# A change to a kernel

A Trainium2 kernel in raw Bass. Each change is traced through the code before it is run; then its result is given, and at the end why.

## The inputs

From the reference program:

~~~python
D_MODEL = 1024
BATCH = 1
SEQ = 256
DEPTH = 1
NSA_WIDTH = D_MODEL // 2
POOL_WIDTH = D_MODEL // 4
SGU_WIDTH = D_MODEL // 4
MIX_WIDTH = NSA_WIDTH + POOL_WIDTH + SGU_WIDTH
NSA_HEADS = 8
NSA_KV_GROUPS = 2
HEADS_PER_GROUP = NSA_HEADS // NSA_KV_GROUPS
HEAD_DIM = NSA_WIDTH // NSA_HEADS
KV_WIDTH = NSA_KV_GROUPS * HEAD_DIM
GATE_WIDTH = NSA_HEADS * 3
CMP_STRIDE = 16
CMP_LEN = 2 * CMP_STRIDE
CMP_HIDDEN = 2 * HEAD_DIM
SEL_BLOCK = 64
SEL_TOPK = 16
N_LOCAL_SEL = 2
SEL_RATIO = SEL_BLOCK // CMP_STRIDE
SEL_AGG = (1.0, 2.0, 2.0, 2.0, 1.0)
FORCE_SCORE = 1e9
WINDOW = 512
Q_BLOCK = 128
REL_BUCKETS = 32
REL_MAX_DIST = 1024
POOL_WINDOWS = (2, 4, 8, 16)
POOL_GROUPS = len(POOL_WINDOWS)
POOL_CH = POOL_WIDTH // POOL_GROUPS
SGU_GROUPS = 4
SGU_CH = SGU_WIDTH // SGU_GROUPS
SGU_CHUNK = 128
IN_WIDTHS = (NSA_WIDTH, KV_WIDTH, KV_WIDTH, KV_WIDTH, KV_WIDTH, KV_WIDTH, KV_WIDTH,
             GATE_WIDTH, POOL_WIDTH, SGU_WIDTH, SGU_WIDTH)
MEM_LEN = 256
def setup_inputs(seed=0):
    out = dict(first_inputs(seed))
    for name, value in second_inputs(seed + 1).items():
        if name != "x":
            out[name + "_2"] = value
    return out
def setup_inputs(seed=0):
    import zlib
    import numpy as np
    out = dict(_drawn_inputs(seed))
    spreads = {}
    factors = {'cmp_b1': 8.0,
     'cmp_b2': 8.0,
     'sgu_norm_b': 8.0,
     'conv_b': 6.794,
     'norm_mix_2': 5.807,
     'gdn_norm_2': 8.0,
     'dsa_q_norm_2': 8.0,
     'dsa_k_norm_2': 8.0,
     'conv_dw_b_2': 8.0,
     'conv_ln_g_2': 64.0,
     'conv_ln_b_2': 43.938,
     'norm_mem_2': 8.0,
     'norm_cross_2': 8.0,
     'xa_q_norm_2': 8.0,
     'xa_k_norm_2': 8.0,
     'norm_mlp_2': 15.185}
    for name, (base, spread) in spreads.items():
        noise = np.random.default_rng([zlib.crc32(name.encode()), seed]).standard_normal(out[name].shape)
        drawn = base * np.exp(spread * noise) if base else spread * noise
        out[name] = __import__('jax').numpy.asarray(drawn.astype(out[name].dtype))
    for name, factor in factors.items():
        out[name] = (out[name] * factor).astype(out[name].dtype)
    return out
~~~

## The kernel

This version passes the check below. Parts that the changes do not touch are left out, as marked.

~~~python
from contextlib import ExitStack
import numpy as np
import concourse.bass as bass
from concourse import mybir
F32 = mybir.dt.float32
F32R = mybir.dt.float32r
ALU = mybir.AluOpType
ACT = mybir.ActivationFunctionType
AX = mybir.AxisListType.X
P = 128
SEQ = 256
TT = SEQ // P
D = 1024
KD = D // P
# ... lines 15 to 23 left out
CMP_LEN = 32
# ... lines 25 to 38 left out
DSA_TOPK = 64
# ... lines 40 to 65 left out
CON, NCON = columns([
# ... lines 67 to 71 left out
CON_FIRST = CON["root_bias"][1]
PAR_FIRST = PAR["gains"][1]
EPS_VALUES = [EPS, 64 * EPS, P * EPS, 0, 0, 0, 0, 0]
GAIN = {n: i for i, n in enumerate(["mix", "memkv", "mem", "ffn", "mix2", "mem2", "cross", "mlp"])}
# ... lines 76 to 124 left out
MIX_ORDER = (2, 3, 0, 1)
TOPK_ROUNDS = DSA_TOPK // 8
MLP_LAG = 2
MEM_DIM = D // MEM_HEADS
STATS = [(n, t) for n in ("mix", "memkv", "out_post", "mem", "mem2", "wo_post", "ffn", "down_post", "mix2", "cross", "mlp") for t in range(TT)] + [
# ... lines 130 to 134 left out
        tiles.extend(("normT", stage, t, half) for t in range(TT) for half in range(2))
# ... lines 136 to 160 left out
    tiles.extend(("up", j) for j in range(FFN_PAIRS))
# ... lines 162 to 168 left out
    tiles.extend((("kk", 0), ("kk", 1), ("qk", 0), ("qk", 1), ("ln_var",)))
# ... lines 170 to 188 left out
    tiles.extend((("xq", 0), ("xq_head", 2), ("xs", 0, 0), ("xs", 1, 0), ("xq", 1)))
# ... lines 190 to 212 left out
    for product in ("mv", "o", "out", "wo", "down", "il", "ga", "row_l", "row_d", "ln_mean", "kA", "dl", "vA", "dpT", "out2",
                    "xq_sums", "xwo", "m2"):
        fills += [(product, i) for i in range(1 if product == "ln_mean" else 2 if product in pairs else 4)]
    return tiles, units, fills
def block_kernel(nc, a, out):
    ctx = ExitStack()
    with ctx:
# ... lines 220 to 225 left out
        with nc.sbuf_tensor("x_normed", [P, TT, D], F32) as xn:
            pass
        xn_split = ctx.enter_context(nc.sbuf_tensor("x_normed_split", [P, TT * D], F32R))
        hT = sb("hT", [P, KD, SEQ])
        mixT = sb("mixT", [P, KD, SEQ])
        par = sb("par", [P, NPAR])
        con = sb("con", [P, NCON])
# ... lines 233 to 236 left out
        with nc.sbuf_tensor("arena", [P, ARENA], F32) as arena:
# ... lines 238 to 267 left out
        gains = parc("gains").rearrange("p (s k) -> p s k", k=KD)
# ... lines 269 to 272 left out
        tile_full = sem("tile_full")
        tile_read = [sem(f"tile_read{b}") for b in range(NB)]
        acc_full = sem("acc_full")
        acc_read = sem("acc_read")
        unit_loaded = [sem(f"unit_loaded{s}") for s in range(RING)]
        unit_spent = sem("unit_spent")
        def bank(name):
            return banks[TILE[name] % NB]
        def full(name):
            return tile_full, TILE[name] + 1
        def drained(name):
            return tile_read[TILE[name] % NB], TILE[name] // NB + 1
        def reader(name):
            return tile_read[TILE[name] % NB]
        def acc(name):
            return accs[FILL[name] % 4]
        def acc_filled(name):
            return acc_full, FILL[name] + 1
# ... lines 291 to 317 left out
        def low_there(name):
            return low_drains[name]() if name in low_drains else (acts_low, LOWS[name] + 1)
        last_down = SPLIT[("down", FFN_PAIRS // 2 - 1)]
        def upto(name):
            return sum(u in SPLIT for u in units[:UNIT[name] + 1]) - 1
# ... lines 323 to 330 left out
        def loaded(name):
            return unit_loaded[UNIT[name] % RING], 16 * (UNIT[name] // RING + 1)
# ... lines 333 to 335 left out
        first_consts_in = sem("first_consts_in")
# ... lines 337 to 344 left out
        rstd_ready = sem("rstd_ready")
        normed = sem("x_normed_ready")
# ... lines 347 to 428 left out
        norm_target = {"mem": cut(24576, KD, SEQ), "mem2": mixT}
# ... lines 430 to 528 left out
        STATI = {n: i for i, n in enumerate(STATS)}
        def stat(name, j=0):
            c = 2 * STATI[name] + j
            return stats[:, c:c + 1]
        hT_free = {"mix": None, "memkv": full(("gates_parts",)), "mem": acc_filled(("mv", 3)), "mem2": acc_filled(("out", 3)), "ffn": full(("mk", 3)),
# ... lines 534 to 547 left out
        for u in units:
            if u in LAST_OF_UNIT:
                continue
            product = u[0]
# ... lines 552 to 565 left out
        def source(u):
# ... lines 567 to 598 left out
            return (2, D), rows(a[{"out2": "w_out2", "xwo": "xa_wo", "m2": "mlp_w2"}[kind]], i)
        block = ctx.enter_context(nc.Block())
        @block.sync
        def _(sp):
            def load(u):
                i = UNIT[u]
                if i >= RING:
                    held = units[i - RING]
                    sp.wait_ge(*((low_ready, SPLIT[held] + 1) if held in SPLIT else LAST_OF_UNIT[held]))
                shape, src = source(u)
# ... lines 609 to 615 stand in the diff
            sp.dma_start(hots[0:REL_BUCKETS + 1, :], a["hots"]).then_inc(hots_in, 16)
            sp.dma_start(par[:, PAR_FIRST:], a["params"][:, PAR_FIRST:]).then_inc(params_in, 16)
            for u in units[2:4]:
                load(u)
            sp.dma_start(con[:, CON_FIRST:], a["consts"][:, CON_FIRST:]).then_inc(consts_in, 16)
            for u in units[4:]:
                load(u)
            for t in range(TT):
                for half in range(2):
                    sp.wait_ge(*acc_drained(("m2", 2 * t + half)))
                    sp.dma_start(out[P * t:P * t + P, 512 * half:512 * half + 512], x[:, t, 512 * half:512 * half + 512]
                                 ).then_inc(out_done, 16)
            sp.wait_ge(out_done, 16 * 2 * TT)
        @block.gpsimd
        def _(pool):
# ... lines 631 to 635 left out
            def rstd(name, halves, n=D):
                pool.wait_ge(squares, STATI[name] + 1)
# ... lines 638 to 640 left out
                pool.tensor_tensor(stat(name), stat(name), conc("neg_half")[:, 0:1], ALU.pow).then_inc(rstd_ready, 1)
# ... lines 642 to 646 left out
            pool.wait_ge(first_consts_in, 16)
# ... lines 648 to 696 left out
            def conv_taps(first, end):
                for w in range(first, end):
                    term = conv_term[w % 2]
                    link(pool.tensor_scalar(term, y_pad[:, 1, w:w + SEQ], dw[:, 1, w:w + 1], None, ALU.mult))
                    ins = pool.tensor_tensor(conv_y[:, 1, :], conv_y[:, 1, :], term, ALU.add)
                    if w == CONV_TAPS - 1:
                        ins.then_inc(conv_out, 1)
                    else:
                        link(ins)
# ... lines 706 to 736 left out
            pool.wait_ge(*acc_filled(("dl", 3)))
# ... lines 738 to 748 left out
        def _(act):
# ... lines 750 to 754 left out
            def square(name, views):
                if STATI[name]:
                    act.wait_ge(squares, STATI[name])
# ... lines 758 to 771 left out
            def high_parts(last):
                while split_done[0] < min(last + 1, len(split_units)):
                    i = split_done[0]
                    u = split_units[i]
                    act.wait_ge(*loaded(u))
                    if held_before[u] is not None:
                        act.wait_ge(*LAST_OF_UNIT[held_before[u]])
                    act.activation(slot_of(u)[:, 0, :], weights(u, 2048), ACT.Copy).then_inc(high_ready, 1)
                    split_done[0] += 1
            def high_rows(stage):
                for t in range(TT):
                    for half in range(2):
                        act.wait_ge(*drained(("normT", stage, t, half)))
# ... lines 785 to 790 stand in the diff
            high_parts(upto("q0"))
            high_rows("mix")
            high_parts(upto("kcvc"))
            def halves(name):
                return bank(name)[:, :].rearrange("p (c t) -> p c t", c=2)
            for i in range(2):
                name = (f"q{i}",)
                drain(name, qT[:, 2 * i:2 * i + 2, :], halves(name), scale=DK ** -0.5).then_inc(reader(name), 1)
                high_parts(upto("kskw") + i)
            drain(("kcvc",), kcvcT, halves(("kcvc",))).then_inc(reader(("kcvc",)), 1)
            act.wait_ge(*full(("normT", "mix", 1, 1)))
            act.dma_start(xn[:, :, :], a["mem"].rearrange("(t p) d -> p t d", p=P)).then_inc(mem_in, 16)
# ... lines 803 to 856 left out
            for t in range(TT):
                for half in range(2):
                    f = ("mv", 2 * t + half)
                    act.wait_ge(*acc_filled(f))
                    act.activation(vm[:, t, 512 * half:512 * half + 512], acc(f)[:, :], ACT.Copy).then_inc(acc_read, 1)
            def high_mix(product, c, src, ready=None):
                if ready is not None:
                    act.wait_ge(*ready)
                act.activation(mix_part(product, 0, c), src, ACT.Copy).then_inc(acts_high, 1)
            high_parts(upto(("out", MIX_ORDER[1])))
# ... lines 867 to 869 left out
                high_mix("out", c, mixT[:, 2 * c:2 * c + 2, :])
            for c in MIX_ORDER[2:]:
# ... lines 872 to 881 stand in the diff
                    square((stage, t), [x[:, t, :]])
            post_squares("out", "out_post")
# ... lines 884 to 886 left out
            act.wait_ge(*full(("normT", "mem", 1, 1)))
            act.dma_start(xn[:, :, :], a["mem2"].rearrange("(t p) d -> p t d", p=P)).then_inc(mem2_in, 16)
            drain_keys(3)
            high_parts(upto(("mq", 2)))
            def drain_queries(c):
                drain(("mq", c), qmT[:, 2 * c:2 * c + 2, :], halves(("mq", c)), scale=MEM_DIM ** -0.5).then_inc(reader(("mq", c)), 1)
            for c in range(3):
# ... lines 894 to 901 left out
                elif c == 1:
                    high_parts(upto(("wo", 0)))
                    for t in range(TT):
                        act.wait_ge(rstd_ready, STATI[("mem2", t)] + 1)
                        act.activation(xn[:, t, :], xn[:, t, :], ACT.Copy, scale=stat(("mem2", t))).then_inc(normed, 1)
            for hp in range(2):
                if hp:
                    high_parts(upto(("wo", 2)))
                    drain_queries(3)
                for t in range(TT):
# ... lines 912 to 914 left out
                        ins = act.activation(mprobs[t][:, h, :], bank(("ms", t, hp))[:, SEQ * j:SEQ * j + SEQ], ACT.Exp,
                                             bias=msoft[:, t, 0, h:h + 1], accum_out=msoft[:, t, 1, h:h + 1])
# ... lines 917 to 924 stand in the diff
            drain_cross_keys(0)
            high_rows("ffn")
# ... lines 927 to 929 left out
            def last_tap(j):
                name = ("up", j)
# ... lines 932 to 938 left out
            def gate_gelu(j):
                act.wait_ge(*drained(("up", j)))
# ... lines 941 to 1117 left out
            def squares_of_sum(product, stage):
                for t in range(TT):
                    act.wait_ge(*acc_drained((product, 2 * t + 1)))
# ... lines 1121 to 1150 left out
            for j in range(MLP_UNITS):
# ... lines 1152 to 1156 left out
                if j >= 3:
                    act.wait_ge(unit_spent, SPENT[("m2", j - 3)])
# ... lines 1159 to 1162 left out
        def _(dve):
# ... lines 1164 to 1168 left out
            def scale_rows(stage, src):
                for t in range(TT):
                    dve.wait_ge(rstd_ready, STATI[(stage, t)] + 1)
                    dve.tensor_scalar(xn[:, t, :], src(t), stat((stage, t)), None, ALU.mult).then_inc(normed, 1)
            def low_rows(stage, t, half):
                high, low = act_s[stage]
                at = slice(4 * half, 4 * half + 4), slice(P * t, P * t + P)
# ... lines 1176 to 1198 stand in the diff
                    dve.wait_ge(*free)
                pieces = [(t, half) for t in range(TT) for half in range(2)]
                for t, half in pieces:
                    name = ("normT", stage, t, half)
                    dve.wait_ge(*full(name))
                    g = gains[:, GAIN[stage], 4 * half:4 * half + 4].unsqueeze(2).broadcast_to([P, 4, P])
                    dve.tensor_tensor(to[:, 4 * half:4 * half + 4, P * t:P * t + P],
# ... lines 1206 to 1211 left out
            def low_parts(last):
                while split_done[0] < min(last + 1, len(split_units)):
                    i = split_done[0]
                    dve.wait_ge(high_ready, i + 1)
                    slot = slot_of(split_units[i])
                    dve.tensor_tensor(slot[:, 1, :], weights(split_units[i], 2048), slot[:, 0, :], ALU.subtract
                                      ).then_inc(low_ready, 1)
                    split_done[0] += 1
# ... lines 1220 to 1243 left out
            for t in range(TT):
                first = P * t + P - CMP_LEN
# ... lines 1246 to 1248 left out
            def score_heads(t, first, end):
                n = P * (t + 1)
                for h in HEAD_ORDER[first:end]:
                    f = ("s", t, h)
                    dve.wait_ge(*acc_filled(f))
# ... lines 1254 to 1260 left out
            def compressed_scores(t):
# ... lines 1262 to 1272 left out
                dve.tensor_tensor(cmp_p[:, t, :, 0:NCMP], cmp_p[:, t, :, 0:NCMP],
                                  soft[:, t, 0, :, 0:1].broadcast_to([P, HEADS, NCMP]), ALU.add).then_inc(neg_max, 1)
# ... lines 1275 to 1284 left out
            for t in range(TT):
                dve.wait_ge(*drained(("v",)))
                link(dve.bn_stats(v_moments[:, t, :], v_g[:, t, :]))
                dve.bn_aggr(stats[:, 2 * STATI[("sgu", t)]:2 * STATI[("sgu", t)] + 2], v_moments[:, t, :]).then_inc(sgu_stat, 1)
# ... lines 1289 to 1304 left out
            dve.tensor_tensor(mixT[:, 4:6, :], bank(name)[:, :].rearrange("p (c t) -> p c t", c=2),
                              parc("pool_scale").unsqueeze(2).broadcast_to([P, 2, SEQ]), ALU.mult).then_inc(reader(name), 1)
# ... lines 1307 to 1317 left out
            for t in range(TT):
                dve.wait_ge(exped, (HEADS + 1) * (t + 1))
                den = soft[:, t, 1, :, 0:3]
                link(dve.tensor_reduce(soft[:, t, 1, :, 0], cmp_p[:, t, :, 0:NCMP], AX, ALU.add))
# ... lines 1322 to 1324 left out
                dve.tensor_tensor(cmp_p[:, t, :, 0:NCMP], cmp_p[:, t, :, 0:NCMP],
                                  den[:, :, 0:1].broadcast_to([P, HEADS, NCMP]), ALU.mult).then_inc(weighed, 1)
                for h in range(HEADS):
                    dve.tensor_tensor(probs[t][h], probs[t][h],
# ... lines 1329 to 1335 stand in the diff
                dve.wait_ge(*full(name))
                dve.tensor_copy(cmp_pT[:, :, P * t:P * t + P], bank(name)[:, 0:SEQ].rearrange("p (g t) -> p g t", g=GROUPS)
                                ).then_inc(reader(name), 1)
            def low_mix(product, c, src):
                dve.wait_ge(*high_there(("mix", product, c)))
                return dve.tensor_tensor(mix_part(product, 1, c), src, mix_part(product, 0, c), ALU.subtract)
            for h in range(HEADS):
# ... lines 1343 to 1349 left out
                elif h == 6:
                    dve.wait_ge(*acc_filled(("o", 0)))
                for t in range(TT):
                    name = ("pT", t, h)
                    n = t + 1
                    dve.wait_ge(*full(name))
# ... lines 1356 to 1364 stand in the diff
                        dve.scalar_tensor_tensor(out=xn[:, t, c], in0=acc((product, 2 * t + half))[:, :],
                                                 scalar=stat((stage, t)), in1=post_gain[:, c], op0=ALU.mult,
                                                 op1=ALU.mult).then_inc(acc_read, 1)
                    dve.wait_ge(*acc_drained((product, 2 * t + 1)))
                    dve.tensor_tensor(x[:, t, :], x[:, t, :], xn[:, t, :], ALU.add).then_inc(x_done, 1)
                    dve.wait_ge(x_done, 2 * (n_gain - 1) + t + 1)
            for c in MIX_ORDER[2:]:
                low_mix("out", c, acc(("o", c))[:, :].rearrange("p (c t) -> p c t", c=2)).then_inc(acc_read, 1)
            low_parts(upto(("mq", 1)))
            post_norm("out", "out_post", 1)
# ... lines 1375 to 1384 left out
            def memory_weights(hp):
                for t in range(TT):
# ... lines 1387 to 1389 left out
                    dve.tensor_tensor(mprobs[t][:, 2 * hp:2 * hp + 2, :], mprobs[t][:, 2 * hp:2 * hp + 2, :],
                                      den.unsqueeze(2).broadcast_to([P, 2, SEQ]), ALU.mult).then_inc(weighed, 1)
# ... lines 1392 to 1397 left out
            def memory_lows(c):
                low_mix("wo", c, bank(("mo", c))[:, :].rearrange("p (c t) -> p c t", c=2)).then_inc(reader(("mo", c)), 1)
            memory_maxima(0)
            memory_weights(0)
            low_parts(upto(("wo", 1)))
# ... lines 1403 to 1408 left out
            memory_lows(1)
            memory_turned(1, 1)
# ... lines 1411 to 1418 stand in the diff
                name = ("up", j)
                dve.wait_ge(tap2, j + 1)
                for s in (1, 2):
                    for g in range(2):
                        c = conv[j % 3][:, g, s:SEQ]
                        ins = dve.scalar_tensor_tensor(out=c, in0=bank(name)[:, SEQ * g:SEQ * g + SEQ - s],
                                                       scalar=cw[:, j, g, 2 - s:3 - s], in1=c, op0=ALU.mult, op1=ALU.add)
# ... lines 1426 to 1456 left out
            def conv_taps(first, end):
                y = conv_y[:, 0, :]
                for w in range(first, min(end, CONV_TAPS)):
                    src = y_pad[:, 0, w:w + SEQ]
                    if w == 0:
                        ins = dve.tensor_scalar(y, src, dw[:, 0, 0:1], parc("dw_b")[:, 0:1], ALU.mult, ALU.add)
                    else:
                        ins = dve.scalar_tensor_tensor(out=y, in0=src, scalar=dw[:, 0, w:w + 1], in1=y, op0=ALU.mult,
                                                       op1=ALU.add)
                    if w == CONV_TAPS - 1:
# ... lines 1467 to 1475 stand in the diff
            conv_taps(18, 27)
            gconv = parc("gdn_conv").rearrange("p (c w) -> p c w", w=4)
# ... lines 1478 to 1522 left out
            def topk_rounds(t, n):
                if rounds_done[t] == 0:
                    dve.wait_ge(idx_causal, t + 1)
                for _ in range(n):
                    rounds_done[t] += 1
                    link(dve.max(top8[:, t, :], idx_score[t]))
                    ins = dve.match_replace(out=idx_score[t], in_to_replace=top8[:, t, :], in_values=idx_score[t],
                                            imm_value=PICKED)
                    if rounds_done[t] == TOPK_ROUNDS:
                        ins.then_inc(picked, 1)
                    else:
                        link(ins)
# ... lines 1535 to 1552 left out
            for i in range(4):
                f = ("row_l", i)
                dve.wait_ge(*acc_filled(f))
                dve.tensor_tensor(qkv[:, 2 * i:2 * i + 2, :], qkv[:, 2 * i:2 * i + 2, :],
                                  acc(f)[:, :].rearrange("p (c t) -> p c t", c=2), ALU.mult).then_inc(acc_read, 1)
            for i, (raw, n, gain) in enumerate(((dqT, 2, "dq_norm"), (dkT, 1, "dk_norm"))):
                f = ("row_d", i)
                dve.wait_ge(*acc_filled(f))
                out = raw.rearrange("p c t -> p (c t)") if n == 2 else raw
                dve.scalar_tensor_tensor(out=out, in0=out, scalar=parc(gain), in1=acc(f)[:, 0:SEQ * n], op0=ALU.mult,
                                         op1=ALU.mult).then_inc(acc_read, 1)
            dve.wait_ge(*acc_drained(("row_l", 3)))
            for i in range(2):
                name = ("br", i)
                dve.wait_ge(*full(name))
# ... lines 1568 to 1574 stand in the diff
                ins = dve.scalar_tensor_tensor(out=conv_y[:, c, :], in0=acc(f)[:, 0:SEQ], scalar=-1.0 / SEQ, in1=conv_y[:, c, :],
                                               op0=ALU.mult, op1=ALU.add)
            ins.then_inc(acc_read, 1)
            def heads(name):
                return bank(name)[:, :].rearrange("p (h d) -> p h d", h=GDN_HEADS)
            def acc_heads(f):
                return acc(f)[:, :].rearrange("p (h d) -> p h d", h=GDN_HEADS)
            def col(t, kind):
                return gate_cols[:, t, kind, :].unsqueeze(2).broadcast_to([P, GDN_HEADS, P])
            def blocks_of(name):
                return bank(name)[:, 0:SEQ].rearrange("p (h i) -> p h i", h=GDN_HEADS)
            for kind in ("kk", "qk"):
                for t in range(TT):
                    name = (kind, t)
                    dve.wait_ge(*full(name))
# ... lines 1590 to 1596 stand in the diff
                dve.wait_ge(*acc_filled(f))
                dve.tensor_tensor(bke[t], acc_heads(f), col(t, 1), ALU.mult)
                dve.tensor_tensor(kdec[t], acc_heads(f), col(t, 2), ALU.mult).then_inc(acc_read, 1)
            def values_by_token(t):
                f = ("vA", t)
                dve.wait_ge(*acc_filled(f))
                dve.tensor_tensor(bv[t], acc_heads(f), col(t, 0), ALU.mult).then_inc(acc_read, 1)
            def conv_scaled():
                dve.wait_ge(*drained(("ln_var",)))
                link(dve.reciprocal(conv_sq[:, 0, :], conv_sq[:, 0, :]))
                dve.tensor_tensor(conv_y, conv_y, conv_sq[:, 0:1, :].broadcast_to([P, 2, SEQ]), ALU.mult).then_inc(conv_norm, 1)
            def sparse_maxima(t):
                dve.wait_ge(dmask_ready, t + 1)
                for par in range(2):
                    f = ("dl", 2 * t + par)
                    n = P * (t + 1)
                    dve.wait_ge(*acc_filled(f))
# ... lines 1614 to 1619 left out
                    ins.then_inc(acc_read, 1)
# ... lines 1621 to 1626 left out
            def sparse_turned(t):
                for par in range(2):
                    f = ("dpT", 2 * t + par)
                    n = t + 1
                    dve.wait_ge(*acc_filled(f))
                    dve.tensor_copy(dprobsT[par][:, :, 0:n, P * t:P * t + P],
                                    acc(f)[:, 0:SEQ * n].rearrange("p (j s t) -> p j s t", j=2, s=n)
                                    ).then_inc(acc_read, 1)
# ... lines 1635 to 1641 left out
            def signed(level):
                for t in range(TT):
                    name = ("y", level, t)
                    dve.wait_ge(*full(name))
                    dve.tensor_tensor(step_s[level % 2][t], blocks_of(name),
# ... lines 1647 to 1652 stand in the diff
            conv_scaled()
            sparse_maxima(0)
# ... lines 1655 to 1660 left out
            low_parts(upto(("out2", MIX_ORDER[0])))
# ... lines 1662 to 1675 left out
            for n in range(NCHUNK):
# ... lines 1677 to 1681 left out
                else:
# ... lines 1683 to 1685 left out
                    dve.scalar_tensor_tensor(out=v_new[r, :, :], in0=heads(name)[r, :, :], scalar=-1.0, in1=u_n[t][r, :, :],
                                             op0=ALU.mult, op1=ALU.add).then_inc(reader(name), 1)
# ... lines 1688 to 1701 left out
                if n == 1:
                    for c in MIX_ORDER[:2]:
                        low_mix("out2", c, mixT[:, 2 * c:2 * c + 2, :]).then_inc(acts_low, 1)
# ... lines 1705 to 1717 left out
                dve.tensor_tensor(mixT[:, 2 * i:2 * i + 2, :], zT[:, 2 * i:2 * i + 2, :],
                                  bank(name)[:, :].rearrange("p (c t) -> p c t", c=2), ALU.mult).then_inc(reader(name), 1)
# ... lines 1720 to 1734 stand in the diff
                dve.tensor_scalar(xq_root[:, hp], acc(("xq_sums", hp))[:, 0:4].rearrange("p (t j) -> p t j", t=TT),
                                  P * EPS, None, ALU.add).then_inc(acc_read, 1)
# ... lines 1737 to 1745 left out
            def cross_weights(t, hp):
# ... lines 1747 to 1749 left out
                dve.tensor_tensor(xprobs[t][:, 2 * hp:2 * hp + 2, :], xprobs[t][:, 2 * hp:2 * hp + 2, :],
                                  den.unsqueeze(2).broadcast_to([P, 2, SEQ]), ALU.mult).then_inc(x_weighed, 1)
# ... lines 1752 to 1756 left out
            def cross_lows(c):
                low_mix("xwo", c, bank(("xo", c))[:, :].rearrange("p (c t) -> p c t", c=2)).then_inc(reader(("xo", c)), 1)
# ... lines 1759 to 1769 left out
            cross_weights(1, 1)
            cross_turned(1, 1)
# ... lines 1772 to 1779 stand in the diff
                dve.wait_ge(*drained(("m1", j)))
                link(dve.tensor_tensor(relu2[j % 2], relu_h[j % 2], relu_h[j % 2], ALU.mult))
                dve.wait_ge(relu_high, j + 1)
# ... lines 1783 to 1789 stand in the diff
                i = TILE[name]
                if i >= NB:
                    pe.wait_ge(tile_read[i % NB], i // NB)
                return banks[i % NB]
            def keep_clock_up(ps, steps):
                for _ in range(steps):
                    pe.matmul(ps[:, :], ident, con[:, 0:512], start=True, stop=True)
            def rows_T(stage, first, t):
                pe.wait_ge(normed, first + t + 1)
                for half in range(2):
                    ps = open_tile(("normT", stage, t, half))
                    for k in range(4):
                        c = P * (4 * half + k)
                        ins = pe.transpose(ps[:, P * k:P * k + P], xn[:, t, c:c + P], ident)
                    ins.then_inc(tile_full, 1)
# ... lines 1805 to 1807 left out
            def rows_there(stage, t):
                for half in range(2):
                    pe.wait_ge(*drained(("normT", stage, t, half)))
            def drained_norm(stage):
                for t in range(TT):
                    for half in range(2):
                        pe.wait_ge(*drained(("normT", stage, t, half)))
            def column_parts(name, unit):
                ps = open_tile(name)
                pe.wait_ge(*loaded(unit))
# ... lines 1818 to 1824 left out
            def token_tile_of_pair(ps, unit, t, c):
                w = weights(unit, KD, 256)
                for k in range(KD):
                    ins = pe.matmul(ps[:, SEQ * c + P * t:SEQ * c + P * t + P], w[:, k, P * c:P * c + P],
                                    hT[:, k, P * t:P * t + P], start=(k == 0), stop=(k == KD - 1))
                return ins
            def pair_by_token_tile(name, unit, stage):
                ps = open_tile(name)
                pe.wait_ge(*loaded(unit))
# ... lines 1834 to 1838 left out
            def norm_and_pair(stage, first, name):
                rows_T(stage, first, 0)
                keep_clock_up(open_tile(("normT", stage, 1, 0)), 1)
                ps = open_tile(name)
                pe.wait_ge(*loaded(name))
                rows_there(stage, 0)
                token_tile_of_pair(ps, name, 0, 0)
                rows_T(stage, first, 1)
                token_tile_of_pair(ps, name, 0, 1)
                rows_there(stage, 1)
                for c in range(2):
                    ins = token_tile_of_pair(ps, name, 1, c)
                ins.then_inc(tile_full, 1)
# ... lines 1852 to 1869 left out
            def cross_values(t, ps, steps):
                for i in steps:
                    if i % 4 == 0:
                        pe.wait_ge(*loaded(("xv", i // 4)))
# ... lines 1874 to 1918 left out
            def split_product_unit(unit, first, last, lhs):
                pe.wait_ge(low_ready, SPLIT[unit] + 1)
                w = split_weights(unit, 2, D)
                for kk in range(2):
                    for t in range(TT):
                        for half in range(2):
                            ins = split_matmul(acc((unit[0], 2 * t + half))[:, :], lambda p: lhs(p, kk, t),
                                               lambda p: w[:, p, kk, 512 * half:512 * half + 512], first and kk == 0,
                                               last and kk == 1)
                            if last and kk == 1:
# ... lines 1929 to 1935 stand in the diff
                            if ready is not None:
                                pe.wait_ge(*ready(n))
                            pe.wait_ge(low_ready, SPLIT[unit] + 1)
# ... lines 1939 to 1944 stand in the diff
                                                   first and n == 0 and kk == 0, last and kk == 1)
                                if last and kk == 1:
                                    ins.then_inc(acc_full, 1)
                        if t == TT - 1 and not last:
                            ins.then_inc(unit_spent, 1)
            def split_product(name, order):
                open_product(name)
                for n, c in enumerate(order[:-2]):
                    pe.wait_ge(*low_there(("mix", name, c)))
                    split_product_unit((name, c), n == 0, False,
                                       lambda p, kk, t: act_s[name][p][:, 2 * c + kk, P * t:P * t + P])
                pair = order[-2:]
# ... lines 1957 to 1959 left out
            def rows_split(stage):
                pe.wait_ge(*low_there(("rows", stage, TT - 1, 1)))
            def open_product(product):
                if FILL[(product, 0)]:
                    pe.wait_ge(acc_read, FILL[(product, 0)])
            pe.wait_ge(first_consts_in, 16)
# ... lines 1966 to 1987 left out
            def score_pair(t, i):
                n = P * (t + 1)
                for h in HEAD_ORDER[2 * i:2 * i + 2]:
                    f = ("s", t, h)
                    if FILL[f] >= 4:
                        pe.wait_ge(acc_read, FILL[f] - 3)
                    pe.matmul(acc(f)[:, 0:2 * n].rearrange("p (j s) -> p j s", j=2), qT[head_rows(h), h % HG, P * t:P * t + P],
                              keysT[head_rows(h), :, 0:n], start=True, stop=True).then_inc(acc_full, 1)
            def compress_blocks():
                ps = open_tile(("cmp_parts",))
                pe.wait_ge(blocks_ready, 1)
                for kv, u in enumerate(("cmp_w1k", "cmp_w1v")):
                    pe.wait_ge(*loaded(u))
# ... lines 2001 to 2097 left out
            def attend(c):
# ... lines 2099 to 2104 left out
                pair = (2 * c, 2 * c + 1)
# ... lines 2106 to 2128 left out
            early, pair = MIX_ORDER[:2], MIX_ORDER[2:]
# ... lines 2130 to 2523 left out
                ins.then_inc(tile_full, 1)
            out2_part(len(out2_steps))
# ... lines 2526 to 2533 stand in the diff
                for t in range(TT):
# ... lines 2535 to 2565 left out
            pe.wait_ge(low_ready, SPLIT[("xq", 1)] + 1)
# ... lines 2567 to 2569 left out
            pe.wait_ge(*acc_drained(("out2", 3)))
            pe.wait_ge(*drained(("xq", 0)))
# ... lines 2572 to 2577 left out
            pe.wait_ge(*drained(("xq", 1)))
# ... lines 2579 to 2585 left out
                return split_steps(("xwo", c), c == 0, c == 1,
                                   lambda p, kk, t: act_s["xwo"][p][:, 2 * c + kk, P * t:P * t + P], steps)
# ... lines 2588 to 2590 left out
            pe.wait_ge(*low_there(("mix", "xwo", 0)))
            pe.wait_ge(low_ready, SPLIT[("xwo", 0)] + 1)
# ... lines 2593 to 2696 left out
~~~

## The check

Each version is built for the chip and then run in the instruction-level simulator with its race detector on. The run must end, and the outputs must be finite and agree with the reference within bounds. A version can fail by a data race, a semaphore race, a deadlock, NaN or inf, wrong values, a read of memory that it has not written, or a refusal by the build. The simulator fills memory that was never written with NaN and refuses most reads of bytes that still belong to an earlier tile. The race detector takes semaphore waits and drains, with what follows from them, as order. Queue order serves between TensorE's matmuls and transposes, except in the row-tile case below; on another engine it does not order a compute instruction's write after an earlier compute instruction's read, whatever the distance. It also counts as data races, when nothing orders them, two engines on one PSUM bank and 32-partition quadrant, reads included; two matmuls from different row tiles of one tiling mode into one bank and quadrant; and two Pool instructions in which different Q7 cores both read or both write the same 16 partitions, the cores being counted from each operand's start partition. A wait on an engine's compute instruction covers its earlier compute instructions. Most reads of SBUF or PSUM bytes last written under another tensor's name are refused, padding included.

## Change 1, to the kernel above

~~~diff
--- before.py
+++ after.py
@@ -609,7 +609,6 @@
                 sp.dma_start(weights(u, *shape), src).then_inc(unit_loaded[i % RING], 16)
             sp.dma_start(x[:, 0, :], a["x"][0:P, :]).then_inc(x_in[0], 16)
             sp.dma_start(x[:, 1, :], a["x"][P:2 * P, :]).then_inc(x_in[1], 16)
-            sp.dma_start(con[:, 0:CON_FIRST], a["consts"][:, 0:CON_FIRST]).then_inc(first_consts_in, 16)
             sp.dma_start(par[:, 0:PAR_FIRST], a["params"][:, 0:PAR_FIRST]).then_inc(first_params_in, 16)
             for u in units[:2]:
                 load(u)
@@ -785,6 +784,7 @@
                         act.activation(act_s[stage][0][:, 4 * half:4 * half + 4, P * t:P * t + P],
                                        norm_target.get(stage, hT)[:, 4 * half:4 * half + 4, P * t:P * t + P], ACT.Copy
                                        ).then_inc(acts_high, 1)
+            act.dma_start(con[:, 0:CON_FIRST], a["consts"][:, 0:CON_FIRST]).then_inc(first_consts_in, 16)
             for t in range(TT):
                 act.wait_ge(x_in[t], 16)
                 square(("mix", t), [x[:, t, :]])
@@ -872,10 +872,12 @@
                 act.wait_ge(*acc_filled(("o", 1)))
                 high_mix("out", c, acc(("o", c))[:, :].rearrange("p (c t) -> p c t", c=2))
             high_parts(upto(("mq", 1)))
-            def post_squares(product, stage):
+            def post_squares(product, stage, between=None):
                 for t in range(TT):
                     act.wait_ge(*acc_filled((product, 2 * t + 1)))
                     square((stage, t), [acc((product, 2 * t + half))[:, :] for half in range(2)])
+                    if t == 0 and between is not None:
+                        between()
             def next_squares(stage, n_updates):
                 for t in range(TT):
                     act.wait_ge(x_done, n_updates + t + 1)
@@ -917,8 +919,7 @@
                     ins.then_inc(reader(("ms", t, hp)), 1)
             for c in range(4):
                 high_mix("wo", c, halves(("mo", c)), full(("mo", c)))
-            high_parts(upto(("up", 1)))
-            post_squares("wo", "wo_post")
+            post_squares("wo", "wo_post", lambda: high_parts(upto(("up", 1))))
             next_squares("ffn", 2)
             def drain_cross_keys(c):
                 drain(("xk", c), xkT[:, 2 * c:2 * c + 2, :], halves(("xk", c))).then_inc(reader(("xk", c)), 1)
@@ -1176,23 +1177,29 @@
                 dve.wait_ge(*high_there(("rows", stage, t, half)))
                 dve.tensor_tensor(low[:, *at], norm_target.get(stage, hT)[:, *at], high[:, *at], ALU.subtract
                                   ).then_inc(acts_low, 1)
+            def scale_tile(stage, t):
+                dve.wait_ge(rstd_ready, STATI[(stage, t)] + 1)
+                dve.tensor_scalar(xn[:, t, :], x[:, t, :], stat((stage, t)), None, ALU.mult).then_inc(normed, 1)
+            def turned_tile(stage, t):
+                to = norm_target.get(stage, hT)
+                for half in range(2):
+                    name = ("normT", stage, t, half)
+                    dve.wait_ge(*full(name))
+                    g = gains[:, GAIN[stage], 4 * half:4 * half + 4].unsqueeze(2).broadcast_to([P, 4, P])
+                    dve.tensor_tensor(to[:, 4 * half:4 * half + 4, P * t:P * t + P],
+                                      bank(name)[:, :].rearrange("p (k t) -> p k t", k=4), g,
+                                      ALU.mult).then_inc(reader(name), 1)
+            def low_rows_of(stage):
+                for t in range(TT):
+                    for half in range(2):
+                        low_rows(stage, t, half)
             def norm_by_token_tile(stage):
-                to = norm_target.get(stage, hT)
                 if hT_free[stage] is not None:
                     dve.wait_ge(*hT_free[stage])
                 for t in range(TT):
-                    dve.wait_ge(rstd_ready, STATI[(stage, t)] + 1)
-                    dve.tensor_scalar(xn[:, t, :], x[:, t, :], stat((stage, t)), None, ALU.mult).then_inc(normed, 1)
-                    for half in range(2):
-                        name = ("normT", stage, t, half)
-                        dve.wait_ge(*full(name))
-                        g = gains[:, GAIN[stage], 4 * half:4 * half + 4].unsqueeze(2).broadcast_to([P, 4, P])
-                        dve.tensor_tensor(to[:, 4 * half:4 * half + 4, P * t:P * t + P],
-                                          bank(name)[:, :].rearrange("p (k t) -> p k t", k=4), g,
-                                          ALU.mult).then_inc(reader(name), 1)
-                for t in range(TT):
-                    for half in range(2):
-                        low_rows(stage, t, half)
+                    scale_tile(stage, t)
+                    turned_tile(stage, t)
+                low_rows_of(stage)
             def drain_norm(stage):
                 free, to = hT_free[stage], norm_target.get(stage, hT)
                 if free is not None:
@@ -1329,7 +1336,7 @@
                                       den[:, h, 1:3].unsqueeze(2).broadcast_to([P, 2, P * (t + 1)]), ALU.mult
                                       ).then_inc(weighed, 1)
                     if h % 4 == 3:
-                        low_parts(upto(("mv", 0)) + 2 * t + h // 4)
+                        low_parts(min(upto(("mv", 1)) + 2 * t + h // 4, upto(("mv", 3))))
             low_parts(upto(("mv", 3)))
             for t in range(TT):
                 name = ("cmp_pT", t)
@@ -1356,9 +1363,11 @@
                     dve.tensor_copy(probsT[h % 4][:, :, 0:n, P * t:P * t + P],
                                     bank(name)[:, 0:SEQ * n].rearrange("p (j s t) -> p j s t", j=2, s=n)
                                     ).then_inc(reader(name), 1)
-            def post_norm(product, stage, n_gain):
+            def post_norm(product, stage, n_gain, between=None):
                 dve.wait_ge(gain_in, 16 * n_gain)
                 for t in range(TT):
+                    if t and between is not None:
+                        between()
                     dve.wait_ge(rstd_ready, STATI[(stage, t)] + 1)
                     for half in range(2):
                         c = slice(512 * half, 512 * half + 512)
@@ -1411,8 +1420,8 @@
             low_parts(upto(("wo", 2)))
             for c in range(2, 4):
                 memory_lows(c)
-            low_parts(upto(("up", 1)))
-            post_norm("wo", "wo_post", 2)
+            low_parts(upto(("up", 0)))
+            post_norm("wo", "wo_post", 2, lambda: low_parts(upto(("up", 1))))
             norm_by_token_tile("ffn")
             cw = parc("conv_w").rearrange("p (j g w) -> p j g w", g=2, w=3)
             def taps(j):
@@ -1467,9 +1476,9 @@
                         ins.then_inc(conv_out_low, 1)
                     else:
                         link(ins)
-            conv_taps(0, 5)
+            conv_taps(0, 2)
             low_parts(upto("ck"))
-            conv_taps(5, 11)
+            conv_taps(2, 11)
             low_parts(upto(("qkv", 0)))
             conv_taps(11, 18)
             low_parts(upto(("qkv", 1)))
@@ -1568,7 +1577,7 @@
                 dve.tensor_tensor(kbT[:, 2 * i:2 * i + 2, :], bank(name)[:, :].rearrange("p (c t) -> p c t", c=2),
                                   kT2[:, 2 * i:2 * i + 2, :], ALU.mult).then_inc(reader(name), 1)
             topk_rounds(0, TOPK_ROUNDS - 7)
-            topk_rounds(1, 3)
+            topk_rounds(1, 5)
             f = ("ln_mean", 0)
             dve.wait_ge(*acc_filled(f))
             for c in range(2):
@@ -1590,7 +1599,7 @@
                     dve.wait_ge(*acc_drained(("ga", t)))
                     dve.tensor_tensor(pair_of[t][:, :, 0, :] if kind == "kk" else qkT[t], blocks_of(name), gamma[t], ALU.mult
                                       ).then_inc(reader(name), 1)
-            topk_rounds(1, TOPK_ROUNDS - 3)
+            topk_rounds(1, 2)
             def keys_by_token(t):
                 f = ("kA", t)
                 dve.wait_ge(*drained(("cols",)))
@@ -1647,6 +1656,7 @@
                                       signs[:, level, :].unsqueeze(1).broadcast_to([P, GDN_HEADS, CHUNK]), ALU.mult
                                       ).then_inc(reader(name), 1)
             signed(0)
+            topk_rounds(1, TOPK_ROUNDS - 7)
             for t in range(TT):
                 keys_by_token(t)
             signed(1)
@@ -1720,15 +1730,22 @@
             for c in MIX_ORDER[2:]:
                 low_mix("out2", c, mixT[:, 2 * c:2 * c + 2, :]).then_inc(acts_low, 1)
             low_parts(upto(("xq", 1)))
-            def add_product(product):
-                for t in range(TT):
-                    for half in range(2):
-                        f = (product, 2 * t + half)
-                        c = slice(512 * half, 512 * half + 512)
-                        dve.wait_ge(*acc_filled(f))
-                        dve.tensor_tensor(x[:, t, c], acc(f)[:, :], x[:, t, c], ALU.add).then_inc(acc_read, 1)
-            add_product("out2")
-            norm_by_token_tile("cross")
+            def add_half(product, t, half):
+                f = (product, 2 * t + half)
+                c = slice(512 * half, 512 * half + 512)
+                dve.wait_ge(*acc_filled(f))
+                dve.tensor_tensor(x[:, t, c], acc(f)[:, :], x[:, t, c], ALU.add).then_inc(acc_read, 1)
+            for half in range(2):
+                add_half("out2", 0, half)
+            if hT_free["cross"] is not None:
+                dve.wait_ge(*hT_free["cross"])
+            scale_tile("cross", 0)
+            turned_tile("cross", 0)
+            for half in range(2):
+                add_half("out2", 1, half)
+            scale_tile("cross", 1)
+            turned_tile("cross", 1)
+            low_rows_of("cross")
             low_parts(upto(("xwo", 0)))
             def cross_means(hp):
                 dve.wait_ge(*acc_filled(("xq_sums", hp)))
@@ -1772,8 +1789,16 @@
             low_parts(upto(("m1", 0)))
             cross_lows(1)
             low_parts(upto(("m1", 1)))
-            add_product("xwo")
-            norm_by_token_tile("mlp")
+            for half in range(2):
+                add_half("xwo", 0, half)
+            add_half("xwo", 1, 0)
+            dve.wait_ge(*hT_free["mlp"])
+            scale_tile("mlp", 0)
+            add_half("xwo", 1, 1)
+            turned_tile("mlp", 0)
+            scale_tile("mlp", 1)
+            turned_tile("mlp", 1)
+            low_rows_of("mlp")
             low_parts(upto(("m1", 2)))
             for j in range(MLP_UNITS):
                 low_parts(upto(("m1", j)) + 3)
@@ -1783,7 +1808,9 @@
                 dve.tensor_tensor(relu2_s[j % 3][:, 1], relu2[j % 2], relu2_s[j % 3][:, 0], ALU.subtract).then_inc(relu_sq, 1)
                 low_parts(before(("m1", j + 1)) + 3)
             low_parts(len(split_units) - 1)
-            add_product("m2")
+            for t in range(TT):
+                for half in range(2):
+                    add_half("m2", t, half)
         @block.tensor
         def _(pe):
             def open_tile(name):
@@ -1929,7 +1956,7 @@
                                 ins.then_inc(acc_full, 1)
                 if not last:
                     ins.then_inc(unit_spent, 1)
-            def split_last_units(unit_names, first, lhs, ready=None):
+            def split_last_units(unit_names, first, lhs, ready=None, at_end=None):
                 for t in range(TT):
                     for n, unit in enumerate(unit_names):
                         if t == 0:
@@ -1939,6 +1966,8 @@
                         w = split_weights(unit, 2, D)
                         last = n == len(unit_names) - 1
                         for kk in range(2):
+                            if at_end is not None and (t, last, kk) == (TT - 1, True, 1):
+                                at_end()
                             for half in range(2):
                                 ins = split_matmul(acc((unit[0], 2 * t + half))[:, :], lambda p: lhs(n, p, kk, t),
                                                    lambda p: w[:, p, kk, 512 * half:512 * half + 512],
@@ -2526,8 +2555,16 @@
             pair = MIX_ORDER[2:]
             split_last_units([("out2", c) for c in pair], False,
                              lambda n, p, kk, t: act_s["out2"][p][:, 2 * pair[n] + kk, P * t:P * t + P],
-                             lambda n: low_there(("mix", "out2", pair[n])))
-            norm_and_pair("cross", 12, ("xq", 0))
+                             lambda n: low_there(("mix", "out2", pair[n])), lambda: rows_T("cross", 12, 0))
+            ps = open_tile(("xq", 0))
+            pe.wait_ge(*loaded(("xq", 0)))
+            for t in range(TT):
+                if t:
+                    rows_T("cross", 12, t)
+                rows_there("cross", t)
+                for c in range(2):
+                    ins = token_tile_of_pair(ps, ("xq", 0), t, c)
+            ins.then_inc(tile_full, 1)
             rows_split("cross")
             def cross_sums(hp):
                 ps = acc(("xq_sums", hp))
~~~

### Trace

1. The hunks, in order.
- Sync/act: the `con[:, 0:CON_FIRST]` load moves from the SP queue to the ACT queue (`first_consts_in`).
- Act: `post_squares` gains `between`. For "wo" the call `high_parts(upto(("up", 1)))` moves from before `post_squares` to after its square t=0 (`high_ready`, split slots, `acc_full`).
- DVE: `norm_by_token_tile` is cut into `scale_tile`, `turned_tile`, `low_rows_of` (`xn`, `hT`, `normed`, tile readers, `acts_low`).
- DVE: the `low_parts` bound in the softmax loop rises by one unit, capped at ("mv", 3).
- DVE: `post_norm` gains `between`. "wo" first runs `low_parts(upto(("up", 0)))`, then ("up", 1) before t=1.
- DVE: conv taps are split at 2 instead of 5. The top-k rounds of t=1 become 5, 2, 1.
- DVE: the cross and mlp adds are interleaved with scaling, and m2 is written as a loop.
- PE: `split_last_units` gains `at_end`, and cross opens its first transposes inside out2.

2. Constants load. One DMA adds 16 and `pool` and `pe` wait for 16, so the count is unchanged. The bytes and the name `con` are unchanged. ACT is a legal HWDGE issuer by the Trainium skill's DMA page. The DMA is issued before `act.wait_ge(x_in[t], 16)`. The act lines 750 to 754 are left out; nothing printed puts an act wait on `first_consts_in` ahead of the DMA.

3. High parts around "wo" on act. Which calls produce the high half of unit ("wo", 3)? The printed calls in order are `high_parts(upto(("mq", 2)))`, then for c == 1 `high_parts(upto(("wo", 0)))`, then for hp = 1 `high_parts(upto(("wo", 2)))`. After the exps come four `high_mix("wo", c, ...)`. In the old code `high_parts(upto(("up", 1)))` came next, ahead of any wait on the product. `high_parts` is a running cursor: `while split_done[0] < min(last + 1, ...)`. After the hp = 1 call it has covered everything up to ("wo", 2).

4. Could an unprinted line cover ("wo", 3)? Lines 912 to 914 stand between `for t in range(TT):` and the exp, where `h` and `j` must be set. Lines 894 to 901 come in program order before the call for ("wo", 2); if they had gone as far as ("wo", 3), that later call would do nothing. Lines 917 to 920 are whole in the diff. So on the printed lines the cursor stands just past ("wo", 2), and ("wo", 3) was covered by the moved call.

5. What does the moved call now wait for? `post_squares` at t=0 runs `act.wait_ge(*acc_filled((product, 2 * t + 1)))`, that is ("wo", 1). Only after that and the square does `between()` run. So the high half of ("wo", 3) is written after acc ("wo", 1) is full.

6. What fills acc ("wo", 1)? `split_last_units` does, for the last pair of units, and it runs t outermost. At t=0, for n=0 and n=1, it does `pe.wait_ge(low_ready, SPLIT[unit] + 1)` before the matmuls. The increment of `acc_full` comes only under `last and kk == 1`, where `last = n == len(unit_names) - 1`, so both units of the pair must be consumed even for t=0. With four wo units (`for c in range(4)`), every one is needed before ("wo", 1) fills, ("wo", 3) included.

7. Who raises `low_ready` for ("wo", 3)? DVE runs `low_parts(upto(("wo", 2)))`, `memory_lows(2)`, `memory_lows(3)`, then `low_parts(upto(("up", 0)))`. Its first trip there is i = SPLIT[("wo", 3)], with `dve.wait_ge(high_ready, i + 1)`. `high_ready` stands at i, since act has made the parts 0 to i - 1. The only printed incrementer is act's activation in `high_parts`. DVE stops there.

8. The circle with its values, s = SPLIT[("wo", 3)]: act waits for `acc_full` to reach FILL[("wo", 1)] + 1; PE waits for `low_ready` >= s + 1 and stands at s; DVE waits for `high_ready` >= s + 1 and stands at s; that increment is act's next work after its wait. No party can move. Does another wo order open it? If the units ran in `MIX_ORDER` (2, 3, 0, 1), then on the printed calls alone the call for ("wo", 0) would cover 2, 3 and 0, the call for ("wo", 2) would add nothing, and ("wo", 1) would be left to the moved call. The circle stays unless ("wo", 2) is the last wo unit. DVE taking ("wo", 1), then ("wo", 2), with chunks 2 and 3 last, points to 0, 1, 2, 3.

9. Was the old order free of it? There act made ("wo", 3), ("up", 0) and ("up", 1) before waiting on ("wo", 1), so DVE and PE ran on. The deferral of the up parts alone would be harmless, because `low_parts` reaches ("wo", 3) before ("up", 0). The harm is that ("wo", 3) rides in the same call.

10. The split of `norm_by_token_tile`: the sequence per tile is identical for "ffn", and `low_rows_of` follows both tiles as before. It closes.

11. Top-k: `TOPK_ROUNDS` is 64 // 8 = 8. t=1 now gets 5 + 2 + (8 - 7) = 8 rounds; before, 3 + 5 = 8. `picked` is incremented at round 8 only, so the total holds. The last round still precedes `sparse_maxima(0)`. Conv taps run 0 to 2 and 2 to 11, with none skipped.

12. Low parts for mv: t=1, h=7 gives upto(("mv", 1)) + 3, capped by `min` at ("mv", 3). Whether act is a unit ahead in time depends on lines 803 to 856, which are left out.

13. Cross: can `at_end` inside out2 block? It needs `normed` 13, hence x tile 0, hence fills ("out2", 0) and ("out2", 1). Those got their `acc_full` during t=0 of `split_last_units`, before the (t=1, last, kk=1) call. `add_half` takes exactly these two first, and `squares_of_sum` waits for `acc_drained((product, 2 * t + 1))`, reached after two adds. The xq tile is opened between the transposes of normT 0 and those of normT 1, as in `norm_and_pair`. It closes.

14. Mlp: fills 0, 1, 2 are added, then tile 0 is scaled. The square of t=0 needs only fill 1 drained. Fill 3 is added before `turned_tile("mlp", 0)` and needs no transposes if PE finishes xwo first; that part of PE is left out. `add_half("m2", ...)` keeps the order of four.

15. Weighing. Steps 3 to 8 give a circular wait across act, PE and DVE. It depends on no timing and is met well before the cross and mlp places. One way out is a hidden production of ("wo", 3) ahead of the printed call for ("wo", 2), which would make that call idle. The forecast is a deadlock at the wo product.

Verdict before the run: it deadlocks (chance of passing: 9 in 100).

### Result

The version deadlocked.

~~~text
DeadlockException: Deadlock detected!
simulate(): machine quiescent with 52 timeline(s) still parked — deadlock:
  core 0 I-122: parked on SemWait { wait: SyncWait { sync_type: semaphore, id: 112, ant_name: Some("weights_low_ready"), wait_mode: sem_ge_imm, wait_value: Some(25), wait_reg: None }, receive_overhead_ns: 0 }
  core 0 I-2077: parked on SemWait { wait: SyncWait { sync_type: semaphore, id: 111, ant_name: Some("weights_high_ready"), wait_mode: sem_ge_imm, wait_value: Some(25), wait_reg: None }, receive_overhead_ns: 7 }
  core 0 I-410: parked on SemWait { wait: SyncWait { sync_type: semaphore, id: 127, ant_name: Some("squares_summed"), wait_mode: sem_ge_imm, wait_value: Some(11), wait_reg: None }, receive_overhead_ns: 35 }
[cut]
~~~

## Trying a fix

Steps 3 to 8 found it. The cut message shows waits on `weights_low_ready` and `weights_high_ready` at 25, so s is 24; `squares_summed` at 11 is `STATI[("wo_post", 0)] + 1`. Act must make ("wo", 3) before `post_squares` waits; only the up parts may follow.

~~~diff
--- before.py
+++ after.py
@@ -920,4 +920,5 @@
             for c in range(4):
                 high_mix("wo", c, halves(("mo", c)), full(("mo", c)))
+            high_parts(upto(("wo", 3)))
             post_squares("wo", "wo_post", lambda: high_parts(upto(("up", 1))))
             next_squares("ffn", 2)
~~~

Act raises `high_ready` to 25 before its product wait, so DVE and PE can finish the first token tile, and the up parts still follow its square. The cursor keeps the total of parts unchanged. This assumes the likely order in which ("wo", 3) is the last wo unit. The main risk is a second fault hidden so far: the cross transposes inside out2 wait for `normed`, while act's work ahead of that square is left out. Chance of passing: 77 in 100.

The patched version passed the check.

The run confirms that making ("wo", 3) ahead of the product wait removes the circle; the patched version was not run on a chip. The patch cures the fault: both up parts still follow the square of t=0, and only the move of ("wo", 3) is given up. The order of wo units stayed an assumption, stated as likely. The other hunks passed together with the patch, none of them alone.

## Why change 1 failed

The rule comes from the code: `high_parts` is a running cursor, and whatever an earlier call leaves over is made by the next call that reaches that far. Before the change that next call stood ahead of any wait on the product, which protected the leftover wo unit. The waits are real semaphore waits, and the Trainium skill's page on debugging hangs names an unsatisfiable set of them as a cause of hangs, so a chip would hang too (not run).

The trace in hindsight. The verdict of a deadlock was right. Steps 3 to 8 decided it, with step 5 placing the call behind the `acc_full` wait and step 8 closing the circle.

Step 4 rested partly on lines 912 to 914 and 894 to 901, which are left out; the result bears out that no hidden call made the missing part in time. Step 2 rested on left-out act lines 750 to 754, step 12 on 803 to 856, and step 14 on TensorE lines of xwo. The deadlock comes before the places of steps 13 and 14, and the patched version keeps the code of all four and passes. Step 8's wo order is not printed. Its sentence that the circle stays unless ("wo", 2) is the last wo unit is false: with ("wo", 0) last, the printed call `high_parts(upto(("wo", 0)))` would already have made all four. On the printed calls the stall fits an order in which ("wo", 1) or ("wo", 3) is last, and the pass fits only ("wo", 3) last, as in the order 0, 1, 2, 3 that the step points to.

To carry over. When a call that advances a running cursor is moved behind a wait, list every item it would still produce, not only the one it names. Check whether the producer of the awaited value needs any of them.
